# A change to a kernel

A Trainium2 kernel in raw Bass. Each change is traced through the code before it is run; then its result is given, and at the end why.

## The inputs

From the reference program:

~~~python
D_MODEL = 2048
BATCH = 1
SEQ = 256
DEPTH = 1
DEC_BATCH = 8
DEC_SEQ = 4
PAST_LEN = 1024
PAGE_SIZE = 128
MIX_WIDTH = D_MODEL
A_WIDTH = MIX_WIDTH // 2
A_GROUPS = 8
A_CH = A_WIDTH // A_GROUPS
A_CHUNK = 128
B_WIDTH = MIX_WIDTH - A_WIDTH
B_HEADS = 8
B_HEAD_DIM = B_WIDTH // B_HEADS
B_KV_HEADS = 2
B_GQA = B_HEADS // B_KV_HEADS
IDX_HEADS = 16
IDX_DIM = 64
TOPK_MAX = 256
Q_BLOCK = 128
REL_BUCKETS = 32
REL_MAX_DIST = 128
MEM_LEN = 256
MEM_HEADS = 4
MEM_HEAD_DIM = 128
MEM_WIDTH = MEM_HEADS * MEM_HEAD_DIM
N_GROUPS = 4
EXPERTS_PER_GROUP = 4
N_EXPERTS = N_GROUPS * EXPERTS_PER_GROUP
TOP_K_IN_GROUP = 2
EXPERT_FF = 512
EPS = 1e-6
IN_SIZES = (A_WIDTH, A_WIDTH, B_HEADS * B_HEAD_DIM, B_KV_HEADS * B_HEAD_DIM, B_KV_HEADS * B_HEAD_DIM, IDX_HEADS * IDX_DIM, IDX_DIM, IDX_HEADS)
IN_COLS = 2 * A_WIDTH + B_HEADS * B_HEAD_DIM + 2 * B_KV_HEADS * B_HEAD_DIM + IDX_HEADS * IDX_DIM + IDX_DIM + IDX_HEADS
kernel_name = 'hymba_gmlp_dsa_hmoe_decode_step'
~~~

The reference program's inputs, by name, type and shape:

~~~text
x_prompt: float32 [1, 256, 2048]
x_sample: float32 [8, 4, 2048]
cache_k: float32 [1, 80, 128, 2, 128]
cache_v: float32 [1, 80, 128, 2, 128]
cache_idx_k: float32 [1, 80, 128, 64]
cache_mem_k: float32 [1, 8, 256, 4, 128]
cache_mem_v: float32 [1, 8, 256, 4, 128]
page_table: int32 [8, 8]
mem_prompt: float32 [1, 256, 2048]
norm_mix: float32 [1, 2048]
w_in: float32 [1, 2048, 4688]
a_vnorm: float32 [1, 8, 128]
a_ws: float32 [1, 8, 128, 128]
a_b: float32 [1, 8, 128]
b_qnorm: float32 [1, 128]
b_knorm: float32 [1, 128]
rel_bias: float32 [32, 8]
w_out: float32 [1, 2048, 2048]
norm_mem: float32 [1, 2048]
mem_wq: float32 [1, 2048, 512]
mem_wk: float32 [1, 2048, 512]
mem_wv: float32 [1, 2048, 512]
mem_qnorm: float32 [1, 128]
mem_knorm: float32 [1, 128]
mem_wo: float32 [1, 512, 2048]
norm_ffn: float32 [1, 2048]
w_group: float32 [1, 2048, 4]
b_group: float32 [1, 4]
w_router: float32 [1, 2048, 16]
b_router: float32 [1, 16]
w_gate: float32 [1, 16, 2048, 512]
w_up: float32 [1, 16, 2048, 512]
w_down: float32 [1, 16, 512, 2048]
~~~

## The kernel

This version passes the check below. Parts that the changes do not touch are left out, as marked.

~~~python
import numpy as np
import concourse.bass as bass
from concourse import mybir
from contextlib import ExitStack
F32 = mybir.dt.float32
I32 = mybir.dt.int32
U32 = mybir.dt.uint32
ALU = mybir.AluOpType
ACT = mybir.ActivationFunctionType
AX = mybir.AxisListType
D = 2048
T = 256
NB, NS = 8, 4
R = NB * NS
NT = T + R
# ... lines 16 to 22 left out
NEXP, FF = 16, 512
CAP = 64
NOVF = 8
STRIP = 32
NLIGHT = 5
NEARLY = 2
NFIXED = 2
NFULL = NEXP - NLIGHT
PSTAR = NFULL - 1 + NEARLY
NBK = NFULL + (NLIGHT + 1) // 2
BSTAR = PSTAR - NEARLY // 2
NBLK = NBK + NOVF
EMPTY = 512
BIG = 1.0e30
TAKEN = -3.0e38
SCALE = 128.0 ** -0.5
ROWS = (128, 128, R)
CHUNKS = (9, 7, 8, 6, 4, 5, 2, 3, 0, 1)
TOPK_STEP = 9
# ... lines 42 to 48 stand in the diff
CONST_COLS["iota_t"] = (NCONST, NT)
BUCKET_COLS = NKEY + 384
def t5_bucket(dist):
    d = np.maximum(dist, 0)
    ratio = np.log(np.maximum(d, 1).astype(np.float32) / np.float32(16)) / np.float32(np.log(8.0))
    large = np.minimum(16 + (ratio * np.float32(16)).astype(np.int32), 31)
    return np.where(d < 16, d, large)
def shape_constants():
    c = np.zeros((128, NCONST + NT), np.float32)
    def put(name, a):
        at, w = CONST_COLS[name]
        c[:a.shape[0], at:at + w] = a
# ... lines 61 to 69 left out
    put("pick", np.concatenate([np.tile(np.eye(32, dtype=np.float32), (1, 8)), pick]))
# ... lines 71 to 74 left out
    r, s = np.ogrid[0:32, 0:4]
    put("newcausal", np.where(s <= r % 4, 0, -BIG).astype(np.float32))
    r, h, q = np.ogrid[0:128, 0:8, 0:4]
    put("relmask", ((r // 32 == q) & (h >= 0)).astype(np.float32).reshape(128, 32))
    put("tok", (p + 128 * np.arange(3)[None, :] - EMPTY).astype(np.float32))
    put("sub", (p % 16).astype(np.float32))
    put("page", (p // 16 == np.arange(8)[None, :]).astype(np.float32))
    put("iota_e", np.broadcast_to(np.arange(16), (128, 16)).astype(np.float32))
    put("iota_b", np.broadcast_to(np.arange(8), (128, 8)).astype(np.float32))
# ... lines 84 to 89 stand in the diff
        bu = t5_bucket(PAST + qq - np.arange(NKEY))
        bk[qq * 32 + bu, np.arange(NKEY)] = 1
    bu = t5_bucket(255 - np.arange(384))
    bk[bu, NKEY + np.arange(384)] = 1
    return c, bk
def decode_step(nc, consts, buckets, x_prompt, x_sample, cache_k, cache_v, cache_idx_k, cache_mem_k,
# ... lines 96 to 100 left out
    with ctx:
# ... lines 102 to 114 left out
        def early(w):
            at = cursor[0]
# ... lines 117 to 134 left out
        X = sb("X", 6144)
        hx = X[:, :].rearrange("p (t d) -> p t d", t=3)
# ... lines 137 to 145 left out
        C_ = NC[:, KT * NT:2 * KT * NT]
        mixT = C_[:, :].rearrange("p (k t) -> p k t", k=KT)
        memT = C_[:, 0:4096].rearrange("p (k t) -> p k t", k=KT)
        XNN = sb("XNN", 4400 + 2048)
        XN = XNN[:, 0:4400]
# ... lines 151 to 161 left out
        natS = sb("natS", 256)
        SQ = sb("SQ", 1024)
# ... lines 164 to 174 left out
        small = sb("small", 512)
        ids = sb("ids", 128, I32)
# ... lines 177 to 183 left out
        def cc(name, rows=128):
            at, w = CONST_COLS[name]
            return cst[0:rows, at:at + w]
        ident = cc("ident")
        PS = ctx.enter_context(nc.psum_tensor("PS", [128, 8, 512], F32))
# ... lines 189 to 192 left out
        def S(name):
            if name not in sems:
                sems[name] = ctx.enter_context(nc.semaphore(name))
            return sems[name]
# ... lines 197 to 199 left out
        ITEMS = [("in", c, win_v[:, :, c * 512:min(c * 512 + 512, w_in.shape[2])]) for c in CHUNKS[:6]]
# ... lines 201 to 205 left out
        NITEM = len(ITEMS)
# ... lines 207 to 234 left out
        RAW_ITEMS = (("in", 9), ("in", 7), ("in", 8))
# ... lines 236 to 324 left out
        gain_x = gcol[:, 48:64].rearrange("p (h i) -> p i h", h=2).unsqueeze(3).broadcast_to([128, 8, 2, CAP])
        sg, hid = C_[:, 2560:3072], C_[:, 3072:3584]
        hT = C_[:, 3584:3840].rearrange("p (f r) -> p f r", f=4)
        hTs = C_[:, 4416:4416 + 4 * STRIP].rearrange("p (f r) -> p f r", f=4)
        sg_star, hid_star = SQ[:, 0:256], SQ[:, 256:512]
        ysb = XN[:, 0:2048].rearrange("p (b x) -> p b x", b=2)
        tabS = sb("tabS", NBLK, U32)
        tabF = small[:, 256:256 + 3 * NBLK]
# ... lines 333 to 345 stand in the diff
            return p if p < NFULL - 1 else NFULL - 1 + (p - NFULL + 1) // 2 if p < PSTAR else BSTAR + (p - PSTAR) // 2 + (p > PSTAR)
        def hidden_of(p):
            return p + 1 + (p > PSTAR)
        def strips_before(p):
            return 2 * (p - NFULL + 1)
# ... lines 351 to 357 stand in the diff
        row_hot = SQ[:, 0:6 * CAP].rearrange("p (n r) -> p n r", n=6)
        hot0, rank0, passed0 = natS[:, 64:256].rearrange("p (t r) -> p t r", t=3), natS[:, 24:27], natS[:, 28:31]
        blk_tab = SQ[:, 6 * CAP:6 * (CAP + 3 * NBLK)].rearrange("p (n b) -> p n b", n=6)
        blk_tok, blk_wgt, blk_rs = (blk_tab[:, :, NBLK * i:NBLK * (i + 1)] for i in range(3))
        blk_hot = SQ[:, 6 * CAP + 18 * NBLK:6 * CAP + 24 * NBLK].rearrange("p (n b) -> p n b", n=6)
        MU = len(UNITS)
        UNITS_M = [(t, h, 256) for t in range(2) for h in range(4)]
        NLOT = NEXP * NL
# ... lines 366 to 372 stand in the diff
            v = route[:, r_at[0]:r_at[0] + w]
            r_at[0] += w
            return v if len(shape) == 1 else v.rearrange("p (t n) -> p t n", t=shape[0])
# ... lines 376 to 380 left out
        lower = SQ[:, 6 * CAP:6 * CAP + 256].rearrange("p (e f) -> p e f", e=16)
# ... lines 382 to 399 left out
        def item_normed(eng, n):
            done = [m for m in range(NITEM) if ITEMS[m][0] not in ("mv", "out", "mq") and ITEMS[m][:2] not in RAW_ITEMS]
            eng.wait_ge(S("normed"), done.index(n) + 1)
        def item_out(eng, n):
            if n in FOLDED:
                eng.wait_ge(S("misc_free"), groups_through(("fold", n)))
            else:
                eng.wait_ge(S("acc_out"), n + 1)
        def bc(ap, axis, shape):
            return ap.unsqueeze(axis).broadcast_to(shape)
        @block.sync
        def _(sp):
            for t in range(2):
                sp.dma_start(hx[:, t, :], x_prompt[0, t * 128:(t + 1) * 128, :]).then_inc(S(f"x_in{t}"), 16)
            sp.dma_start(hx[0:R, 2, :], x_sample.rearrange("b s d -> (b s) d")).then_inc(S("x_in2"), 16)
            n = 0
            for kind, c, wv in ITEMS + [("wo", c, wo_v[:, :, c * 512:(c + 1) * 512]) for c in range(4)]:
                if (kind, c) == ("out", 2):
                    rw = routeW.rearrange("p (k n) -> p k n", k=KT)
                    sp.wait_ge(S("routew_zero"), 1)
                    for cols, w in ((rw[:, :, 0:4], w_group), (rw[:, :, 4:20], w_router)):
                        sp.dma_start(cols, w[0].rearrange("(k p) n -> p k n", p=128)).then_inc(S("routew_in"), 16)
                    for cols, b in ((routeB[:, 0:4], b_group), (routeB[:, 4:20], b_router)):
                        sp.dma_start(cols, bass.AP(b.tensor, 0, [[0, 128], [1, b.shape[1]]])).then_inc(S("routew_in"), 16)
                if n == 0:
                    sp.dma_start(W80, wv).then_inc(S("w80_in"), 16)
                    n = 4
                    continue
                for q in range(4 if kind != "wo" else 1):
                    if n >= 2 * NSLOT:
                        sp.wait_ge(S("ring_free"), n - NSLOT + 1)
# ... lines 431 to 433 left out
                    if n == 9:
                        sp.wait_ge(S("x_laid_v"), 4)
                        sp.wait_ge(S("x_laid_a"), 8)
                        sp.dma_start(xts, C_).then_inc(S("xT_saved"), 16)
                        for t in range(2):
                            sp.dma_start(memX[:, t, :], mem_prompt[0, t * 128:(t + 1) * 128, :]).then_inc(S(f"mem_in{t}"), 16)
            sp.wait_ge(S("stored_in6"), 16 * 5)
            for e in range(NEXP):
                expert = e
                if e == NFIXED:
                    sp.wait_ge(S("hot_ready"), 3)
                if e >= NFIXED:
                    expert = sp.value_load(ids_order[:, e:e + 1], min_val=0, max_val=NEXP - 1)
                for i, (wv, part) in enumerate(LOTS):
                    lot = NL * e + i
                    sp.wait_ge(S("moe_free"), lot + 1)
                    if lot == 4:
                        sp.wait_ge(S("stored_mv0"), 16)
                    sp.dma_start(ring_at[lot % NRING], lot_of(wv, expert, part)).then_inc(S(f"moe_in{lot % NRING}"), 16)
            sp.wait_ge(S("route_ready"), 1)
            nov = sp.value_load(ids_nov, min_val=0, max_val=NOVF)
            sp.wait_ge(S("moe_free"), FREED)
            with sp.Fori(0, NOVF) as b:
                with sp.If(b < nov):
                    e = sp.value_load(ids[0:1, bass.ds(b + 91, 1)], min_val=0, max_val=NEXP - 1)
# ... lines 459 to 471 stand in the diff
            pool.wait_ge(S("misc_ready"), groups_through("memory_rows"))
            ik = cache_idx_k[0].rearrange("n (i r) d -> (n i) (r d)", r=8)
            ck = cache_k[0].rearrange("n (i r) c d -> (n i) (r c d)", r=8)
            cv = cache_v[0].rearrange("n (i r) c d -> (n i) (r c d)", r=8)
            def gather(out, table, b, done):
                nc.gpsimd.indirect_dma_start(out, None, table, bass.IndirectOffsetOnAxis(ap=gidx[:, b:b + 1], axis=0))\
                    .then_inc(S(done), 16)
# ... lines 479 to 512 left out
            for t in range(3):
                pool.wait_ge(S("row_out"), 4 * t + 4)
                pool.dma_start(nsc[t * 128:t * 128 + ROWS[t], :], hx[0:ROWS[t], t, :]).then_inc(S("n_out"), 16)
# ... lines 516 to 518 left out
            def block_rows(b, buf, done):
                nc.gpsimd.indirect_dma_start(xg[:, buf, :], None, nsc.rearrange("t (h d) -> (t h) d", h=2),
                                             bass.IndirectOffsetOnAxis(ap=tabS[:, b:b + 1], axis=0),
                                             bounds_check=2 * NT - 1, oob_is_err=False).then_inc(S(done), 16)
            for b in range(1, NBK):
                if b >= 2:
                    pool.wait_ge(S("xt_ready"), b - 1)
                block_rows(b, b % 2, f"xg_in{b % 2}")
            pool.wait_ge(S("route_ready"), 1)
            nov = pool.value_load(ids_nov, min_val=0, max_val=NOVF)
            for b in range(NOVF):
# ... lines 530 to 535 stand in the diff
            ring_n, misc = [0], [0]
            def acc(n, t):
                return PS[:, strip_bank(n) if t == 2 else 3 * (n % 2) + t, :]
            def first_rows():
# ... lines 540 to 563 left out
            def strips(lhs, q, n, ws, width, st, sp_):
# ... lines 565 to 606 left out
            def fold(n):
# ... lines 608 to 625 left out
            def done(last):
# ... lines 627 to 655 left out
            def index_pair(i):
# ... lines 657 to 660 left out
                banks = (group(), group())
# ... lines 662 to 681 left out
            def index_raw(j):
                pe.wait_ge(S("misc_free"), groups_through(("keys", 2 * j + 1)))
                banks = (group(), group())
# ... lines 685 to 915 left out
            for q in range(4):
                next_slot()
                pe.wait_ge(S("h_laid"), 4 * q + 4)
                for h in range(4):
# ... lines 920 to 927 left out
                    if (q, h) == (1, 2):
# ... lines 929 to 934 left out
                        mm(PS[:, 5, 2:2 + R], cc("ones"), sq_tmp[:, T:NT], start=False, stop=True).then_inc(S("h_sums"), 1)
# ... lines 936 to 1075 left out
            for x in range(2):
                for t in range(3):
                    for half in range(2):
                        at = half * 1024 + x * 512
                        last = mm(PS[64 * half:64 * half + 64, 2 + x, :], hot0[0:ROWS[t], t, :], hx[0:ROWS[t], t, at:at + 512],
                                  start=t == 0, stop=t == 2)
                last.then_inc(S("route_sum"), 1)
            keep_clock(1)
            def rows_t(k):
                for i in range(8):
# ... lines 1086 to 1094 stand in the diff
                                  ysb[rows, k, 512 * x:512 * x + 512], start=True, stop=True)
                    else:
                        for x in range(2):
                            last = mm(PS[32 * x:32 * x + 32, banks + half, :], slot_w[rows, k, T:NT],
                                      ysb[rows, k, 512 * x:512 * x + 512], start=True, stop=True)
                return last
            def combine_step(k, s):
                if s == 0:
                    if k < NFULL - 1:
# ... lines 1104 to 1114 stand in the diff
                pe.wait_ge(S("comb_free"), b * NCOMB_OV + (NCOMB_IN + s))
                for half in range(2):
                    rows = slice(64 * half, 64 * half + 64)
                    last = mm(PS[:, 6 + half, :], slot_w[rows, 0, TOKENS[s // 2]:TOKENS[s // 2] + 128],
                              ysb[rows, 0, 512 * (s % 2):512 * (s % 2) + 512], start=True, stop=True)
                last.then_inc(S("comb"), 1)
            def lots_of(landed, g):
                return [landed(2 * g + half).rearrange("p (k n) -> p k n", k=8) for half in range(2)]
# ... lines 1123 to 1153 left out
            def light_gate_up(x, sub, landed, between):
                for kt in range(KT):
                    if kt % 3 == 2:
                        between(kt // 3)
                    if kt % 8 == 0:
                        weights = lots_of(landed, kt // 8)
                    for c, last in enumerate(strip_products(x, sub, 2, weights, kt)):
                        if kt % 8 == 7 and c % 2:
                            last.then_inc(S("moe_free"), 1)
            def strip_hidden_t(src):
                for f in range(4):
                    for c in range(2):
                        rows = slice(64 + 32 * c, 96 + 32 * c)
# ... lines 1167 to 1183 stand in the diff
                    last = put(PS[:, bank, 64 * f:64 * f + 64], hid[64:128, f:FF:4], cst[64:128, 64:128])
                return last
            def down_products(bank, w, f):
                for x in range(2):
# ... lines 1188 to 1199 left out
            def star_down(landed):
                for q in range(2):
                    w = landed(4 + q).rearrange("p (f n) -> p f n", f=2)
                    for f in range(2 * q, 2 * q + 2):
                        down_products(4, w, f)
# ... lines 1205 to 1215 stand in the diff
                    lot = NL * p + i
                    pe.wait_ge(S(f"moe_in{lot % NRING}"), 16 * (lot // NRING + 1))
                    return ring_at[lot % NRING]
                return landed
# ... lines 1220 to 1226 left out
            block_rows_t(0)
            keep_clock(1)
            def tables(s):
# ... lines 1230 to 1238 stand in the diff
                if p == PSTAR:
                    pe.wait_ge(S("xt_laid"), BSTAR + 2)
                    star_gate_up(lots_at(p), gap(p))
                    pe.wait_ge(S("hidden"), PSTAR + 1)
                    hidden_t(2).then_inc(S("ht_ready"), 1)
                    combine_step(COMBINED_IN[p], 4)
                    pe.wait_ge(S("hidden"), PSTAR + 2)
                    strip_hidden_t(hid_star).then_inc(S("ht_ready"), 1)
                    pe.wait_ge(S("ht_laid"), PSTAR + 2)
# ... lines 1248 to 1250 left out
                if p < NFULL - 1:
# ... lines 1252 to 1254 left out
                    pe.wait_ge(S("hidden"), p + 1)
                    hidden_t().then_inc(S("ht_ready"), 1)
                    if p:
                        combine_step(p - 1, 4)
                    pe.wait_ge(S("ht_laid"), p + 1)
                    if p:
# ... lines 1261 to 1266 stand in the diff
                    block_rows_t(b + 1)
                pe.wait_ge(S("hidden"), hidden_of(p))
# ... lines 1269 to 1279 stand in the diff
                            with pe.If(o < nov):
                                def landed(i):
                                    lots = len(range(SPARE[i], NLOT, NRING))
# ... lines 1283 to 1286 left out
                                pe.wait_ge(S("xt_laid"), o + (NBK + 1))
                                gate_up(landed, lambda s: None)
                                pe.wait_ge(S("hidden"), o + (NEXP + 2))
                                hidden_t(2).then_inc(S("ht_ready"), 1)
                                pe.wait_ge(S("ht_laid"), o + (NEXP + 2))
                                down(landed, 0)
# ... lines 1293 to 1313 stand in the diff
            own = Chain(act, "act_step")
            misc = [0]
            act.dma_start(ident, consts[:, 0:128]).then_inc(S("ident_in"), 16)
            for i, g in enumerate((norm_mix, norm_mem, norm_ffn, norm_mix)):
# ... lines 1318 to 1320 left out
            def row_squares():
                for t in range(2):
# ... lines 1323 to 1325 left out
                    A(nT_[:, 0:D], hx[:, t, :], ACT.Square, accum_out=xss[:, t:t + 1]).then_inc(S("rowsq"), 1)
                for t in range(1, 3):
                    for q in range(4):
                        act.wait_ge(S("xr_ready"), 4 * t + q + 1)
                        rows = PS[:, (4 * t + q) % 8, :].rearrange("p (k t) -> p k t", k=4)[:, :, 0:ROWS[t]]
                        A(xT[:, 4 * q:4 * q + 4, t * 128:t * 128 + ROWS[t]], rows, ACT.Copy).then_inc(S("x_laid_a"), 1)
# ... lines 1332 to 1494 left out
            act.dma_start(relR, bass.AP(rel_bias.tensor, 0, [[0, 4], [8, 32], [1, 8]])).then_inc(S("rel_in"), 16)
            act.dma_start(ids[:, 16:80], bass.AP(page_table.tensor, 0, [[0, 128], [1, NB * NPAGE]])).then_inc(S("pt_in"), 16)
# ... lines 1497 to 1501 left out
            def bias_tables():
                bank = take()
                own(A(TOEP[0:8, :], bank[0:8, 0:384], ACT.Copy))
                A(biasSm[0:R, 1024:NKEY], bank[0:R, 384:388], ACT.Copy).then_inc(S("misc_free"), 1)
# ... lines 1506 to 1510 left out
            for i, g in ((0, b_qnorm), (1, b_knorm), (3, mem_knorm)):
                act.dma_start(gh[:, 128 * i:128 * i + 128], bass.AP(g.tensor, 0, [[0, 128], [1, 128]])).then_inc(S("gh_in"), 16)
            act.dma_start(gav[:, :], bass.AP(a_vnorm.tensor, 0, [[0, 128], [1, 1024]])).then_inc(S("gh_in"), 16)
            for j in range(4):
                act.dma_start(gavS[32 * j:32 * j + 32, :].rearrange("p (c d) -> p c d", c=2),
                              bass.AP(a_vnorm.tensor, 128 * j, [[0, 32], [512, 2], [1, 128]])).then_inc(S("gh_in"), 16)
            for c in range(2):
                for j in range(4):
                    act.dma_start(abS[32 * j:32 * j + 32, c:c + 1],
                                  bass.AP(a_b.tensor, 512 * c + 128 * j, [[0, 8], [1, 4], [1, 1]])).then_inc(S("ws_in"), 16)
                    act.dma_start(wsS[32 * j:32 * j + 32, 4 * c:4 * c + 4],
                                  bass.AP(a_ws.tensor, (4 * c + j) * 128 * 128, [[0, 8], [128, 4], [1, 4]])).then_inc(S("ws_in"), 16)
# ... lines 1523 to 1525 left out
            for n in range(N_OUT):
# ... lines 1527 to 1546 left out
                if n == 6:
                    act.wait_ge(S("toep_out"), 16)
                    act.dma_start(biasT, bass.AP(toep.tensor, 127, [[384, 128], [128 * 385, 8], [1, 256]])).then_inc(S("biasT_in"), 16)
# ... lines 1550 to 1566 left out
            for x in range(2):
# ... lines 1568 to 1571 left out
                for part in range(3):
# ... lines 1573 to 1575 left out
                    else:
                        A(PTs[0:R, x, 1024:1152], PS[0:R, 6 + g % 2, 0:128], ACT.Copy).then_inc(S("kt_free"), 1)
# ... lines 1578 to 1589 left out
            for k in range(KT):
                act.wait_ge(S("h_add"), k + 1)
                A(nT[:, k, :], hT1[:, k, :], ACT.Copy, scale=gcol[:, 16 + k:17 + k]).then_inc(S("h_laid"), 1)
# ... lines 1593 to 1609 left out
            for u in range(len(UNITS_M) + 4):
                if u < len(UNITS_M):
                    t, h, _ = UNITS_M[u]
                    act.wait_ge(S("unit_max"), MU + u + 1)
                    A(SQv[:, u % 4, :], PS[:, u % 2, 0:256], ACT.Exp, bias=st_neg[:, u % 4:u % 4 + 1],
                      scale=q_rs[:, 4 * t + h:4 * t + h + 1], accum_out=st_sum[:, u % 4:u % 4 + 1]).then_inc(S("unit_exp"), 1)
# ... lines 1616 to 1644 left out
            for k in range(KT):
                act.wait_ge(S("h_add"), KT + k + 1)
                A(nT2[:, k, :], hT2[:, k, :], ACT.Copy, scale=gcol[:, 32 + k:33 + k]).then_inc(S("h_laid"), 1)
# ... lines 1648 to 1650 left out
            def rows_out(g):
                t, q = g // 4, g % 4
                act.wait_ge(S("row_turned"), g + 1)
                A(hx[0:ROWS[t], t, 512 * q:512 * q + 512], PS[0:ROWS[t], q, :], ACT.Copy).then_inc(S("row_out"), 1)
# ... lines 1655 to 1662 left out
            def full_silu(p):
                at = 2 * NBLK + block_of(p)
                act.wait_ge(S("moe_free"), NL * p + NRING + 4)
                A(sg[64:128, :], PS[0:64, 2, :], ACT.Silu, scale=tabF[0:64, at:at + 1]).then_inc(S("silu"), 1)
# ... lines 1667 to 1669 left out
            def strip_hidden(n):
                act.wait_ge(S("ht_ready"), n)
                A(hTs, PS[:, 3, 0:4 * STRIP].rearrange("p (f r) -> p f r", f=4), ACT.Copy).then_inc(S("ht_laid"), 1)
            def strip_rows(b, sub, bank):
                act.wait_ge(S("comb"), NCOMB * (b - 1))
                for x in range(2):
                    last = A(ysb[64 + STRIP * sub:64 + STRIP * sub + STRIP, b % 2, 512 * x:512 * x + 512],
                             PS[64 + 32 * x:96 + 32 * x, bank, :], ACT.Copy)
                last.then_inc(S("y_strips"), 1)
            for p in range(NEXP):
                b, sub = block_of(p), sub_of(p)
# ... lines 1681 to 1683 left out
                elif p == PSTAR:
                    full_silu(p)
                    A(sg_star[64:128, :], PS[0:64, 3, 0:256], ACT.Silu,
                      scale=strips[0:64, 0, BSTAR + 2 - NFULL:BSTAR + 3 - NFULL]).then_inc(S("silu"), 1)
# ... lines 1688 to 1691 left out
                else:
                    act.wait_ge(S("moe_free"), NL * p + NRING + 4)
                    A(sg[64:128, 0:256], PS[0:64, 2, 0:256], ACT.Silu,
                      scale=strips[0:64, sub, b + 1 - NFULL:b + 2 - NFULL]).then_inc(S("silu"), 1)
                    strip_hidden(hidden_of(p))
                    if p < NEXP - 1:
                        act.wait_ge(S("moe_free"), NL * p + NRING + NL)
                        strip_rows(b, sub, 4 + sub)
            act.wait_ge(S("route_ready"), 1)
            nov = act.value_load(ids_nov, min_val=0, max_val=NOVF)
            with act.Fori(0, NOVF) as b:
                with act.If(b < nov):
                    act.wait_ge(S("moe_free"), b * NL + (FREED + 4))
                    act.wait_ge(S("ov_rs"), b + 1)
                    A(sg[64:128, :], PS[0:64, 2, :], ACT.Silu, scale=over_rs[0:64, :]).then_inc(S("silu"), 1)
# ... lines 1707 to 1713 stand in the diff
        def _(dve):
            V = nc.vector
            own = Chain(dve, "dve_step")
            V.memset(small[:, 160:166], 1.0).then_inc(S("x_cleared"), 1)
            own(V.memset(ones_row, 1.0))
            TT, TS, STT = V.tensor_tensor, V.tensor_scalar, V.scalar_tensor_tensor
            def rsqrt(y, x, total, scale, a):
                own(TS(x, total, scale, EPS, ALU.mult, ALU.add))
# ... lines 1722 to 1727 left out
            def first_rows():
# ... lines 1729 to 1749 left out
                for k in range(KT):
                    STT(nT[:, k, :], xT[:, k, :], gcol[:, k:k + 1], PS[:, 6, 0:NT], ALU.mult, ALU.mult).then_inc(S("n_laid"), 1)
# ... lines 1752 to 1764 left out
            def norm_item(n):
# ... lines 1766 to 1768 left out
                row = natS[:, b * 128:b * 128 + 128]
                if kind == "in" and c in (4, 5):
# ... lines 1771 to 1773 left out
                    group_norm(row.unsqueeze(1), 0, 1, gain.unsqueeze(1)).then_inc(S("normed"), 1)
# ... lines 1775 to 1777 left out
                elif c == 6:
# ... lines 1779 to 1782 left out
                    group_norm(row.unsqueeze(1), 0, 1, gain.unsqueeze(1)).then_inc(S("normed"), 1)
# ... lines 1784 to 1795 left out
                else:
                    dve.wait_ge(S("misc_free"), groups_through(("spatial", 0)))
                    own(TT(nat[:, b, :, :], nat[:, b, :, :], vn[:, :, c * 512:c * 512 + 512], ALU.mult))
                    TT(row, row, vnS[:, c, :], ALU.mult).then_inc(S("normed"), 1)
# ... lines 1800 to 1811 left out
            TS(gidx, gsum[:, 0:8], 16.0, cc("sub"), ALU.mult, ALU.add).then_inc(S("gidx_ready"), 1)
            dve.wait_ge(S("rel_in"), 16)
            TT(relX.rearrange("p (h q) -> p h q", h=8), bc(relR, 2, [128, 8, 4]),
               cc("relmask").rearrange("p (h q) -> p h q", h=8), ALU.mult).then_inc(S("rel_ready"), 1)
# ... lines 1816 to 1824 left out
            TT(Wz[:, 0:128].rearrange("p (j r) -> p j r", j=4), bc(wiM, 1, [128, 4, 32]),
               cc("wmask").rearrange("p (j r) -> p j r", j=4), ALU.mult).then_inc(S("wz_ready"), 1)
# ... lines 1827 to 1853 left out
            TT(workS[0:R, PAST:NKEY], PS[64:64 + R, 2, 0:NS], cc("newcausal", R), ALU.add).then_inc(S("scoreS"), 1)
# ... lines 1855 to 1865 left out
            TT(wsN, wsN, bc(cc("tril"), 1, [128, 8, 128]), ALU.mult).then_inc(S("ws_masked"), 1)
            dve.wait_ge(S("biasT_in"), 16)
            def own_unit(u):
# ... lines 1869 to 1879 left out
                TS(buf, buf, st_inv[:, u % 4:u % 4 + 1], None, ALU.mult).then_inc(S("unit_normed"), 1)
# ... lines 1881 to 1898 left out
            TT(maskS[:, PAST:NKEY], maskS[:, PAST:NKEY], cc("newcausal", R), ALU.add).then_inc(S("topkS"), 1)
# ... lines 1900 to 1911 left out
            def sample_probs(x):
# ... lines 1913 to 1915 left out
                TT(PN[:, x * 32:x * 32 + 32].rearrange("p (b s) -> p b s", b=8), bc(PB[:, x, PAST:NKEY], 1, [128, 8, 4]),
                   cc("newmask")[:, x * 32:x * 32 + 32].rearrange("p (b s) -> p b s", b=8), ALU.mult).then_inc(S("s_probs"), 1)
# ... lines 1918 to 1951 left out
            for h in range(4):
                dve.wait_ge(S("q_squared"), h + 1)
                TS(mqTv[:, h, :], PS[:, h, 0:NT], qcol, None, ALU.mult).then_inc(S("q_laid"), 1)
# ... lines 1955 to 1975 left out
            def mem_sample_norm():
                dve.wait_ge(S("m_exp"), 1)
                own(V.reciprocal(rx[:, 2:3], rx[:, 1:2]))
                TS(PBm, PBm, rx[:, 2:3], None, ALU.mult).then_inc(S("m_probs"), 1)
            for u in range(len(UNITS_M) + 1):
                if u < len(UNITS_M):
# ... lines 1982 to 1985 left out
                    at = slice(u % 4, u % 4 + 1)
# ... lines 1987 to 1992 left out
                if v >= 0:
                    at = slice(v % 4, v % 4 + 1)
                    dve.wait_ge(S("unit_exp"), MU + v + 1)
                    own(V.reciprocal(st_inv[:, at], st_sum[:, at]))
                    TS(SQv[:, v % 4, :], SQv[:, v % 4, :], st_inv[:, at], None, ALU.mult).then_inc(S("unit_normed"), 1)
# ... lines 1998 to 2034 left out
            chosen(AS[0:R, 2:3, :], slice(2, 3), R, 1.0, ALU.is_le).then_inc(S("picked"), 1)
# ... lines 2036 to 2052 left out
            TT(hot0, bc(cc("iota_r"), 1, [128, 3, CAP]), bc(rank0, 2, [128, 3, CAP]), ALU.is_equal).then_inc(S("hot_ready"), 1)
# ... lines 2054 to 2100 left out
            TT(blk_wgt, blk_hot, bc(w_tok, 2, [128, 6, NBLK]), ALU.mult).then_inc(S("hot_ready"), 1)
# ... lines 2102 to 2108 left out
            TS(tabS[:, :], PS[:, 7, 0:NBLK], 2.0, cc("half"), ALU.mult, ALU.add).then_inc(S("tab_ready"), 1)
            V.tensor_copy(tabF, PS[:, 7, 0:3 * NBLK]).then_inc(S("tab_ready"), 1)
# ... lines 2111 to 2114 left out
            def add_rows(s, banks=6):
                t, x = s // 2, s % 2
                if s < 4:
                    out = hx[:, t, :].rearrange("p (h x c) -> p h x c", h=2, x=2)[:, :, x, :]
                    return TT(out, out, PS[:, banks:banks + 2, :], ALU.add)
                for x in range(2):
                    out = hx[0:R, 2, :].rearrange("p (h x c) -> p h x c", h=2, x=2)[:, :, x, :]
                    last = TT(out, out, PS[32 * x:32 * x + 32, banks:banks + 2, :], ALU.add)
                return last
            def combined(k, steps):
# ... lines 2125 to 2130 stand in the diff
            own(TT(lo, bc(under[0:1, :], 1, [1, 8, 16]), bc(cc("iota_b", 1), 2, [1, 8, 16]), ALU.is_le))
            own(TT(hi, bc(upto[0:1, :], 1, [1, 8, 16]), bc(cc("iota_b", 1), 2, [1, 8, 16]), ALU.is_gt))
            own(TT(lo, lo, hi, ALU.mult))
            own(TT(lo, lo, bc(cc("iota_e", 1), 1, [1, 8, 16]), ALU.mult))
            own(V.tensor_reduce(r_own, lo, AXX, ALU.add))
            V.tensor_copy(ids_exp, r_own).then_inc(S("route_ready"), 1)
            for sub in range(2):
                for c in range(4):
# ... lines 2139 to 2144 stand in the diff
                dve.wait_ge(S("silu"), p + 1)
                at = 2 * NBLK + block_of(p)
                STT(hid[64:128, :], PS[64:128, 2, :], tabF[64:128, at:at + 1], sg[64:128, :],
                    ALU.mult, ALU.mult).then_inc(S("hidden"), 1)
            def full_rows(p):
                dve.wait_ge(S("moe_free"), NL * p + NRING + NL)
                V.tensor_copy(ysb[:, block_of(p) % 2, :], PSF[:, 2048:3072]).then_inc(S("y_out_psum"), 1)
            def strip_rows(b, sub, bank):
                for x in range(2):
                    last = V.tensor_copy(ysb[STRIP * sub:STRIP * sub + STRIP, b % 2, 512 * x:512 * x + 512],
                                         PS[32 * x:32 * x + 32, bank, :])
                last.then_inc(S("y_strips"), 1)
            def next_rows(b, x):
                dve.wait_ge(S("xt_ready"), b + 1)
                lay_rows(x).then_inc(S("xt_laid"), 1)
# ... lines 2160 to 2167 stand in the diff
                    if p:
                        combined(p - 1, (4,))
                    next_rows(p + 1, XT)
                    full_rows(p)
                elif p == PSTAR:
                    full_hidden(p)
                    dve.wait_ge(S("silu"), PSTAR + 2)
                    STT(hid_star[64:128, :], PS[64:128, 3, 0:256], strips[64:128, 0, BSTAR + 2 - NFULL:BSTAR + 3 - NFULL],
                        sg_star[64:128, :], ALU.mult, ALU.mult).then_inc(S("hidden"), 1)
                    combined(COMBINED_IN[p], (4,))
                    full_rows(p)
# ... lines 2179 to 2191 stand in the diff
                        strip_rows(b, sub, 4 + sub)
            nov = dve.value_load(ids_nov, min_val=0, max_val=NOVF)
            with dve.Fori(0, NOVF) as b:
                with dve.If(b < nov):
                    dve.wait_ge(S("xt_ready"), b + (NBK + 1))
                    lay_rows().then_inc(S("xt_laid"), 1)
                    slot_weights(0, tabF[:, bass.ds(b + NBK, 1)], tabF[:, bass.ds(b + (NBLK + NBK), 1)])
                    TS(over_rs, cc("ones")[:, 0:1], tabF[:, bass.ds(b + (2 * NBLK + NBK), 1)], None, ALU.mult).then_inc(S("ov_rs"), 1)
                    dve.wait_ge(S("silu"), b + (NEXP + 2))
                    STT(hid[64:128, :], PS[64:128, 2, :], over_rs[64:128, :], sg[64:128, :], ALU.mult, ALU.mult)\
                        .then_inc(S("hidden"), 1)
                    dve.wait_ge(S("moe_free"), b * NL + (FREED + NL))
                    V.tensor_copy(ysb[:, 0, :], PSF[:, 0:1024]).then_inc(S("y_out_psum"), 1)
                    for s in range(NCOMB_OV):
                        dve.wait_ge(S("comb"), b * NCOMB_OV + (NCOMB_IN + s + 1))
                        if s < 4:
                            last = add_rows(s)
                        else:
# ... lines 2210 to 2222 stand in the diff
        'b_group', 'w_router', 'b_router', 'w_gate', 'w_up', 'w_down']
_OUTS = [(1, T, D), (NB, NS, D), (1, 1, T, 2, 128), (1, 1, T, 2, 128), (1, 1, T, 64), (1, 1, 256, 4, 128),
         (1, 1, 256, 4, 128), (1, NB, NS, 2, 128), (1, NB, NS, 2, 128), (1, NB, NS, 64), (1, NB, NS, 8, 128)]
# ... lines 2226 to 2242 left out
~~~

## The check

Each version is built for the chip and then run in the instruction-level simulator with its race detector on. The run must end, and the outputs must be finite and agree with the reference within bounds. A version can fail by a data race, a semaphore race, a deadlock, NaN or inf, wrong values, a read of memory that it has not written, or a refusal by the build. The simulator fills memory that was never written with NaN and refuses most reads of bytes that still belong to an earlier tile. The race detector takes semaphore waits and drains, with what follows from them, as order. Queue order serves between TensorE's matmuls and transposes, except in the row-tile case below; on another engine it does not order a compute instruction's write after an earlier compute instruction's read, whatever the distance. It also counts as data races, when nothing orders them, two engines on one PSUM bank and 32-partition quadrant, reads included; two matmuls from different row tiles of one tiling mode into one bank and quadrant; and two Pool instructions in which different Q7 cores both read or both write the same 16 partitions, the cores being counted from each operand's start partition. A wait on an engine's compute instruction covers its earlier compute instructions. Most reads of SBUF or PSUM bytes last written under another tensor's name are refused, padding included.

## Change 1, to the kernel above

~~~diff
--- before.py
+++ after.py
@@ -42,7 +42,7 @@
 CONST_COLS, _at = {}, 0
 for _name, _w in (("ident", 128), ("tril", 128), ("rank", 128), ("ones", 128), ("causal", 128),
                   ("blk", 128), ("pick", 256), ("wmask", 128), ("newmask", 64), ("newcausal", 4),
-                  ("relmask", 32), ("tok", 3), ("sub", 1), ("page", 8), ("iota_e", 16), ("iota_b", 8), ("fold", 32), ("iota_r", 64), ("half", 1)):
+                  ("relmask", 32), ("tok", 3), ("sub", 1), ("page", 8), ("iota_e", 16), ("iota_b", 8), ("fold", 32), ("iota_r", 64), ("half", 1), ("quad", 1)):
     CONST_COLS[_name] = (_at, _w)
     _at += _w
 NCONST = _at
@@ -84,6 +84,7 @@
     put("iota_r", np.broadcast_to(np.arange(64), (128, 64)).astype(np.float32))
     put("iota_t", np.broadcast_to(np.arange(NT) - EMPTY, (128, NT)).astype(np.float32))
     put("half", ((p >= 64) + 2 * EMPTY).astype(np.float32))
+    put("quad", (p // 32 + 4 * EMPTY).astype(np.float32))
     put("fold", (p % 32 == np.arange(32)[None, :]).astype(np.float32))
     bk = np.zeros((128, BUCKET_COLS), np.float32)
     for qq in range(4):
@@ -333,13 +334,17 @@
         rnk, s32, l32, later = (small[:, 352 + 16 * i:368 + 16 * i] for i in range(4))
         strips = small[:, 416:424].rearrange("p (s b) -> p s b", s=2)
         over_rs = small[:, 490:491]
+        last_tab, last_at, last_out = small[:, 424:427], small[:, 428:429], small[:, 430:431]
+        last_hots = natS[:, 64:256].rearrange("p (i t r) -> p i t r", i=2, t=3)
+        last_hot = last_hots[:, 0, :, :]
+        last_rows = XN[:, 0:512]
+        ids_prompt, ids_sample = ids[:, 114:115], ids[:, 115:116]
         iota_t = gh[:, 0:NT]
         slot_w = C_[:, 3840:3840 + 2 * NT].rearrange("p (b t) -> p b t", b=2)
         NCOMB, NCOMB_OV = 5, 6
         KEYS_WITH_Q = 9
         TOKENS = (0, 128, NT - 128)
         ROW0 = NBK * CAP
-        LAST = [(t, x) for t in range(3) for x in range(2)]
         def sub_of(p):
             return p % 2
         def block_of(p):
@@ -351,7 +356,7 @@
         def rows_of(b):
             return XT2 if b == BSTAR + 1 else XT
         COMBINED_IN = {p: p - 1 for p in range(1, NFULL)}
-        COMBINED_IN.update({PSTAR: BSTAR - 1, PSTAR + 1: BSTAR, PSTAR + 2: BSTAR + 1})
+        COMBINED_IN.update({PSTAR: BSTAR - 1, PSTAR + 1: BSTAR, PSTAR + 2: BSTAR + 1, NEXP - 1: NBK - 1})
         ids_nov, ids_exp = ids[0:1, 90:91], ids[0:1, 91:91 + NOVF]
         ids_order = ids[0:1, 16:32]
         ids_slot, ids_blk = ids[:, 80:86], ids[:, 108:114]
@@ -366,7 +371,7 @@
         HELD = [(NLOT - 2 + i) % NRING for i in range(2)]
         SPARE = [i for i in range(NRING) if i not in HELD][:NL]
         FREED = NLOT + NRING - 2
-        NCOMB_IN = NCOMB * (NBK - 1)
+        NCOMB_IN = NCOMB * NBK
         r_at = [0]
         def r(*shape):
             w = int(np.prod(shape))
@@ -459,13 +464,11 @@
                     for i, (wv, part) in enumerate(LOTS):
                         sp.wait_ge(S("moe_free"), b * NL + (FREED - NL + i + 1))
                         sp.dma_start(ring_at[SPARE[i]], lot_of(wv, e, part)).then_inc(S(f"moe_in{SPARE[i]}"), 16)
-            for n, (t, x) in enumerate(LAST):
-                sp.wait_ge(S("y_ready"), n + 1)
-                y, row = (y_prompt, t * 128) if t < 2 else (y_sample, 0)
-                sp.dma_start(bass.AP(y.tensor, row * D + 512 * x, [[D, ROWS[t]], [1024, 2], [1, 512]]),
-                             hx[0:ROWS[t], t, :].rearrange("p (h x c) -> p h x c", h=2, x=2)[:, :, x, :])\
-                    .then_inc(S("y_stored"), 16)
-            sp.wait_ge(S("y_stored"), 16 * len(LAST))
+            sp.wait_ge(S("rows_final"), 1)
+            for t in range(3):
+                y = y_prompt[0, t * 128:(t + 1) * 128, :] if t < 2 else y_sample.rearrange("b s d -> (b s) d")
+                sp.dma_start(y, hx[0:ROWS[t], t, :]).then_inc(S("y_stored"), 16)
+            sp.wait_ge(S("y_stored"), 48)
         @block.gpsimd
         def _(pool):
             pool.wait_ge(S("gidx_ready"), 1)
@@ -530,6 +533,14 @@
                 with pool.If(nov > b):
                     pool.wait_ge(S("xt_ready"), NBK + b)
                     block_rows(NBK + b, 1, "ov_x")
+            pool.wait_ge(S("last_ids"), 1)
+            pool.wait_ge(S("y_stored"), 48)
+            pool.wait_ge(S("last_rows"), 2)
+            for y, at, rows in ((y_prompt[0].rearrange("t (c n) -> (t c) n", c=4), ids_prompt, 4 * T),
+                                (y_sample.rearrange("b s (c n) -> (b s c) n", c=4), ids_sample, 4 * R)):
+                nc.gpsimd.indirect_dma_start(y, bass.IndirectOffsetOnAxis(ap=at, axis=0), last_rows, None,
+                                             bounds_check=rows - 1, oob_is_err=False).then_inc(S("y_put"), 16)
+            pool.wait_ge(S("y_put"), 32)
         @block.tensor
         def _(pe):
             mm, tr = nc.tensor.matmul, nc.tensor.transpose
@@ -1086,9 +1097,9 @@
                     put = tr if i else mm
                     last = put(PS[:, i // 4, (i % 4) * 128:(i % 4) * 128 + 128], xg[:, k, i:D // 2:8], ident)
                 return last
-            def combine(k, s, banks):
+            def combine(k, s, banks, height=64):
                 for half in range(2):
-                    rows = slice(64 * half, 64 * half + 64)
+                    rows = slice(64 * half, 64 * half + height)
                     if s < 4:
                         t, x = s // 2, s % 2
                         last = mm(PS[:, banks + half, :], slot_w[rows, k, 128 * t:128 * t + 128],
@@ -1104,11 +1115,19 @@
                         pe.wait_ge(S("y_out_psum"), k + 1)
                     elif k == BSTAR:
                         pe.wait_ge(S("y_out_psum"), NFULL)
+                    elif k < NBK - 1:
+                        pe.wait_ge(S("y_strips"), 4 * (k - NFULL + 2 - (k > BSTAR)))
                     else:
-                        pe.wait_ge(S("y_strips"), 4 * (k - NFULL + 2 - (k > BSTAR)))
+                        pe.wait_ge(S("y_strips"), 2 * NLIGHT)
                 if NCOMB * k + s:
                     pe.wait_ge(S("comb_free"), NCOMB * k + s)
-                combine(k % 2, s, 6).then_inc(S("comb"), 1)
+                combine(k % 2, s, 6, 64 if k < NBK - 1 else STRIP).then_inc(S("comb"), 1)
+            def last_base():
+                pe.wait_ge(S("last_ids"), 1)
+                for t in range(3):
+                    for c in range(4):
+                        mm(PS[32 * c:32 * c + 32, 5, :], last_hot[0:ROWS[t], t, :], hx[0:ROWS[t], t, 512 * c:512 * c + 512],
+                           start=t == 0, stop=False)
             def combine_over(b, s):
                 if s == 0:
                     pe.wait_ge(S("y_out_psum"), b + (NFULL + 1))
@@ -1167,17 +1186,11 @@
                         last = mm(PS[64 * c:64 * c + 64, 3, STRIP * f:STRIP * f + STRIP], src[rows, f:256:4], cst[rows, rows],
                                   start=True, stop=True)
                 return last
-            def strip_down(bank, w, f):
+            def strip_down(bank, w, f, add=False):
                 for c in range(4):
                     last = mm(PS[32 * c:32 * c + 32, bank, :], hTs[:, f, :], w[:, f % 2, 512 * c:512 * c + 512],
-                              start=f == 0, stop=f == 3)
+                              start=f == 0 and not add, stop=f == 3)
                 return last
-            def last_combine(t, x, banks):
-                for half in range(2):
-                    rows = slice(64 * half, 64 * half + 64)
-                    last = mm(PS[0:ROWS[t], banks + half, :], slot_w[rows, (NBK - 1) % 2, t * 128:t * 128 + ROWS[t]],
-                              ysb[rows, (NBK - 1) % 2, 512 * x:512 * x + 512], start=True, stop=True)
-                last.then_inc(S("last_comb"), 1)
             def hidden_t(bank=3):
                 for f in range(4):
                     put = tr if f else mm
@@ -1205,11 +1218,11 @@
                     for f in range(2 * q, 2 * q + 2):
                         last = strip_down(1, w, f)
                     last.then_inc(S("moe_free"), 1)
-            def light_down(bank, landed, done):
+            def light_down(bank, landed, done, add=False):
                 for q in range(2):
                     w = landed(4 + q).rearrange("p (f n) -> p f n", f=2)
                     for f in range(2 * q, 2 * q + 2):
-                        last = strip_down(bank, w, f)
+                        last = strip_down(bank, w, f, add)
                     done(last, q)
             def lots_at(p):
                 def landed(i):
@@ -1230,9 +1243,17 @@
                 if s == 2:
                     pe.wait_ge(S("hot_ready"), 2)
                     slot_table(7, 0, 3 * NBLK).then_inc(S("route_sum"), 1)
+            def last_gap(s):
+                if s == 0:
+                    combine_step(NBK - 1, 4)
+                if s == 2:
+                    pe.wait_ge(S("comb_free"), NCOMB_IN)
+                    last_base()
             def gap(p):
                 if p == 0:
                     return tables
+                if p == NEXP - 1:
+                    return last_gap
                 return lambda s: combine_step(COMBINED_IN[p], s) if p in COMBINED_IN and s < 4 else None
             for p in range(NEXP):
                 b, sub = block_of(p), sub_of(p)
@@ -1261,6 +1282,9 @@
                         pe.wait_ge(S("y_out_psum"), p)
                     down(lots_at(p), between=(lambda: None) if p else (lambda: block_rows_t(1)))
                     continue
+                if p == NEXP - 1:
+                    for x in range(4):
+                        combine_step(NBK - 1, x)
                 light_gate_up(rows_of(b), sub, lots_at(p), gap(p))
                 if sub and b + 1 < NBK:
                     pe.wait_ge(S("y_strips"), strips_before(p))
@@ -1269,11 +1293,10 @@
                 strip_hidden_t(hid).then_inc(S("ht_ready"), 1)
                 if b + 1 == BSTAR and sub:
                     block_rows_t(BSTAR + 1)
-                if p in COMBINED_IN:
+                if p in COMBINED_IN and p < NEXP - 1:
                     combine_step(COMBINED_IN[p], 4)
                 if p == NEXP - 1:
                     pe.wait_ge(S("route_ready"), 1)
-                    pe.wait_ge(S("comb_free"), NCOMB_IN)
                     nov = pe.value_load(ids_nov, min_val=0, max_val=NOVF)
                     with pe.If(nov > 0):
                         with pe.Fori(0, NOVF) as o:
@@ -1293,21 +1316,12 @@
                                 for s in range(NCOMB_OV):
                                     combine_over(o, s)
                                 pe.wait_ge(S("comb_free"), o * NCOMB_OV + (NCOMB_IN + NCOMB_OV))
+                        last_base()
                 pe.wait_ge(S("ht_laid"), hidden_of(p))
                 if p < NEXP - 1:
                     light_down(4 + sub, lots_at(p), lambda last, q: last.then_inc(S("moe_free"), 1))
                 else:
-                    light_down(4 + sub, lots_at(p), lambda last, q: last.then_inc(S("y_last"), 1))
-            pe.wait_ge(S("y_strips"), 2 * (NLIGHT + 1))
-            for n, (t, x) in enumerate(LAST[:4]):
-                last_combine(t, x, 2 * n)
-            pe.wait_ge(S("y_ready"), 1)
-            for half in range(2):
-                rows = slice(64 * half, 64 * half + 64)
-                for x in range(2):
-                    last = mm(PS[32 * x:32 * x + 32, half, :], slot_w[rows, (NBK - 1) % 2, T:NT],
-                              ysb[rows, (NBK - 1) % 2, 512 * x:512 * x + 512], start=True, stop=True)
-            last.then_inc(S("last_comb"), 1)
+                    light_down(4 + sub, lots_at(p), lambda last, q: last.then_inc(S("y_last"), 1), add=True)
         @block.scalar
         def _(act):
             A = nc.scalar.activation
@@ -1707,7 +1721,7 @@
                     act.wait_ge(S("ht_ready"), b + (NEXP + 2))
                     A(hT, PS[:, 2, 0:256].rearrange("p (f r) -> p f r", f=4), ACT.Copy).then_inc(S("ht_laid"), 1)
             act.wait_ge(S("y_last"), 2)
-            strip_rows(NBK - 1, 1, 5)
+            A(last_rows[:, 256:512], PS[:, 5, 256:512], ACT.Copy).then_inc(S("last_rows"), 1)
             for name, count in stored:
                 act.wait_ge(S(name), count)
         @block.vector
@@ -2125,6 +2139,10 @@
                 for s in steps:
                     dve.wait_ge(S("comb"), NCOMB * k + s + 1)
                     add_rows(s).then_inc(S("comb_free"), 1)
+            for i in range(2):
+                own(TT(last_hots[:, i, :, :], row_hot[:, 3 * i:3 * i + 3, CAP - STRIP:CAP],
+                       bc(blk_hot[:, 3 * i:3 * i + 3, NBK - 1], 2, [128, 3, STRIP]), ALU.mult))
+            own(TT(last_hot, last_hot, last_hots[:, 1, :, :], ALU.add))
             own(TT(upto, under, extra, ALU.add))
             own(V.tensor_copy(ids_nov, upto[0:1, 15:16]))
             lo, hi = (ob.rearrange("p (b e) -> p b e", b=8) for ob in (own_lo, own_hi))
@@ -2139,6 +2157,15 @@
                     rows = 64 * (c // 2) + STRIP * sub
                     V.tensor_copy(strips[32 * c:32 * c + 32, sub, :],
                                   tabF[rows:rows + STRIP, 2 * NBLK + NFULL - 1:2 * NBLK + NBK])
+            for c in range(4):
+                rows = 64 * (c // 2) + STRIP
+                last = V.tensor_copy(last_tab[32 * c:32 * c + 32, :], tabF[rows:rows + STRIP, NBK - 1:3 * NBLK:NBLK])
+                own(last)
+            own(TT(last_tab[:, 2:3], last_tab[:, 2:3], last_tab[:, 1:2], ALU.mult))
+            own(TS(last_at, last_tab[:, 0:1], 4.0, cc("quad"), ALU.mult, ALU.add))
+            own(V.tensor_copy(ids_prompt, last_at))
+            own(TS(last_out, last_at, 4.0 * T, 8192.0, ALU.is_lt, ALU.mult))
+            STT(ids_sample, last_at, -4.0 * T, last_out, ALU.add, ALU.add).then_inc(S("last_ids"), 1)
             def block_weights(b):
                 slot_weights(b % 2, tabF[:, b:b + 1], tabF[:, NBLK + b:NBLK + b + 1])
             def full_hidden(p):
@@ -2160,8 +2187,8 @@
             for p in range(NEXP):
                 b, sub = block_of(p), sub_of(p)
                 if p in COMBINED_IN:
-                    combined(COMBINED_IN[p], range(4))
-                if p < NFULL - 1 or p == PSTAR or sub:
+                    combined(COMBINED_IN[p], range(4 if p < NEXP - 1 else 5))
+                if p < NFULL - 1 or p == PSTAR or p == NEXP - 2 or sub and b < NBK - 1:
                     block_weights(b)
                 if p < NFULL - 1:
                     full_hidden(p)
@@ -2179,13 +2206,14 @@
                     strip_rows(BSTAR + 1, 0, 1)
                 else:
                     dve.wait_ge(S("silu"), hidden_of(p))
-                    STT(hid[64:128, 0:256], PS[64:128, 2, 0:256], strips[64:128, sub, b + 1 - NFULL:b + 2 - NFULL],
-                        sg[64:128, 0:256], ALU.mult, ALU.mult).then_inc(S("hidden"), 1)
+                    scale = strips[64:128, sub, b + 1 - NFULL:b + 2 - NFULL] if p < NEXP - 1 else last_tab[64:128, 2:3]
+                    STT(hid[64:128, 0:256], PS[64:128, 2, 0:256], scale, sg[64:128, 0:256], ALU.mult, ALU.mult)\
+                        .then_inc(S("hidden"), 1)
                     if sub and b + 1 < NBK:
                         next_rows(b + 1, rows_of(b + 1))
                     if sub and b + 1 == BSTAR:
                         next_rows(BSTAR + 1, XT2)
-                    if p in COMBINED_IN:
+                    if p in COMBINED_IN and p < NEXP - 1:
                         combined(COMBINED_IN[p], (4,))
                     if p < NEXP - 1:
                         dve.wait_ge(S("moe_free"), NL * p + NRING + NL)
@@ -2210,13 +2238,12 @@
                             out = hx[0:R, 2, :].rearrange("p (h x c) -> p h x c", h=2, x=2)[:, :, s - 4, :]
                             last = TT(out, out, PS[96:128, 6:8, :], ALU.add)
                         last.then_inc(S("comb_free"), 1)
+                    dve.wait_ge(S("comb_free"), b * NCOMB_OV + (NCOMB_IN + NCOMB_OV))
+                    own(V.tensor_copy(last_out, last_at))
+            dve.wait_ge(S("comb_free"), NCOMB_IN)
+            V.tensor_copy(last_out, last_at).then_inc(S("rows_final"), 1)
             dve.wait_ge(S("y_last"), 2)
-            strip_rows(NBK - 1, 1, 5)
-            for n, (t, x) in enumerate(LAST):
-                dve.wait_ge(S("last_comb"), min(n, 4) + 1)
-                out = hx[0:ROWS[t], t, :].rearrange("p (h x c) -> p h x c", h=2, x=2)[:, :, x, :]
-                rows = PS[:, 2 * n:2 * n + 2, :] if t < 2 else PS[32 * x:32 * x + 32, 0:2, :]
-                TT(out, out, rows, ALU.add).then_inc(S("y_ready"), 1)
+            V.tensor_copy(last_rows[:, 0:256], PS[:, 5, 0:256]).then_inc(S("last_rows"), 1)
 _INS = ['x_prompt', 'x_sample', 'cache_k', 'cache_v', 'cache_idx_k', 'cache_mem_k', 'cache_mem_v', 'page_table',
         'mem_prompt', 'norm_mix', 'w_in', 'a_vnorm', 'a_ws', 'a_b', 'b_qnorm', 'b_knorm', 'rel_bias', 'w_out',
         'norm_mem', 'mem_wq', 'mem_wk', 'mem_wv', 'mem_qnorm', 'mem_knorm', 'mem_wo', 'norm_ffn', 'w_group',
~~~

### Trace

1. The diff in order.
 - `CONST_COLS` gains `quad`, one column, with its `put`.
 - New views: `last_tab`, `last_at` and `last_out` in `small` 424 to 430, `last_hots` over `natS[:, 64:256]`, `last_rows = XN[:, 0:512]`, and `ids` 114 and 115. `LAST` goes.
 - `COMBINED_IN` gains 15: 13, and `NCOMB_IN` goes from 65 to 70.
 - SP stores all of `hx` after `rows_final`, on `y_stored` 48.
 - Pool scatters `last_rows` into both y tensors, on `y_put`.
 - PE: `combine` takes a height, block 13 waits `y_strips` 10, and `last_base` writes bank 5. `last_gap` is new, `strip_down` gains `add`, and the tail combine goes.
 - ACT copies half of bank 5.
 - DVE builds the hots, table and ids, moves `block_weights(13)` to p=14, runs `combined(13)` at p=15, increments `rows_final` and copies the other half of bank 5.

2. Constants. NFULL=11, PSTAR=12, NBK=14, BSTAR=11, NBLK=22. Blocks: p=10,11 give 10, p=12 gives 11, p=13 gives 12, p=14,15 give 13. NCONST goes from 1385 to 1386, so `cst`, if sized by it, grows 4 bytes. `quad` sits below NCONST, beside `half`.

3. Are the indices right? `NBK-1:3*NBLK:NBLK` gives columns 13, 35, 57 (token, weight, rs), a width of 3 that matches `last_tab`. Source rows are 32..63 for c=0,1 and 96..127 for c=2,3, the sub 1 slots. An occupied slot gives 4*(tok-512)+2048+c = 4*tok+c. An empty slot gives 2048+c, beyond 1023. For samples, tok 256..287 gives 0..127 after -1024, prompt rows go to 7168 and up, and empties to 1024 and up. Both bounds hold, and the four-chunk view of y matches c. Tokens within one expert are distinct, so no destination repeats. This closes.

4. Is `natS[:, 64:256]` still being read as `hot0`? PE reads `hot0` in the `route_sum` matmuls. DVE writes `last_hots` after its reads of bank 7 for `tabS` and `tabF`, which come from PE's later `slot_table`. The DVE wait for it is left out, but those reads need it. The order of the six planes (pick by tile) is also left out. The hots are finished before `last_ids`, on which `last_base` waits. Nothing printed contradicts them.

5. Does block 13's early combine deadlock? `y_strips` is raised twice per strip, by DVE and ACT, for p=10, 11, the star strip, 13 and 14: 10 = `2 * NLIGHT`. For s=0 PE waits `comb_free` 65, which DVE reaches with `combined(12, (4,))` at p=14. PE issues steps 0 to 3 before `light_gate_up` and step 4 in `last_gap(0)`. DVE runs `range(5)` before waiting for `silu`, giving `comb_free` 70. At kt=8, s=2, PE waits for 70, which is reachable. No cycle.

6. Is `slot_w` buffer 1 free at p=14? Its last reader is combine 11, step 4, and DVE has seen later `comb` values in `combined(12, range(4))`. PE sees the new weights through `y_strips` 10, raised later by DVE. Height 32 reads rows 0..31 and 64..95, the filled sub 0 rows. The two halves write banks 6 and 7, so different row tiles do not share a bank. This closes.

7. Does the accumulation in bank 5 survive? `last_base` starts each quadrant c at t=0 and adds t=1, 2. The Trainium skill's PSUM page states that `first_mm` clears one bank by the quadrants written, so the four c groups are independent. `strip_down(..., add=True)` has start False for f=0. Printed matmuls between them use banks 2 and 3, with overflow at 0, 1, 2, 6, 7. With overflow, `last_base()` runs again after the loop with start True on the final `hx`. Bank 5 readers from p=13 are covered by `y_strips` 10. The scaling also fits: the second factor becomes rs times weight, while silu keeps rs.

8. Is `hx` stable for the SP store, and y for the scatter? DVE increments `rows_final` after `comb_free` 70, and each overflow pass waits `b*6+76`. SP waits `rows_final`. Pool waits `y_stored` 48, the full total of three DMAs, before scattering. The `own` inside DVE's `Fori` counts one static step; its body is left out, and with no overflow it never runs. No later printed `own` depends on it.

9. Who touches `last_rows`? It is ysb buffer 0, whose readers are combine 12 and the overflow combines. These precede `y_last` on PE, and both writers wait for `y_last` 2. The column ranges are disjoint, and Pool waits `last_rows` 2. The SBUF side closes.

10. How is bank 5 read at the end? ACT runs `act.wait_ge(S("y_last"), 2)` and then `A(last_rows[:, 256:512], PS[:, 5, 256:512], ACT.Copy)`. DVE runs `dve.wait_ge(S("y_last"), 2)` and then `V.tensor_copy(last_rows[:, 0:256], PS[:, 5, 0:256])`. Both cover partitions 0..127 of bank 5, all four quadrants. Is one ordered after the other? Each waits only for PE; each increments `last_rows`, and neither waits on it. DVE's preceding copy raises `rows_final`, which only SP awaits.

11. Does a column split separate them? The Trainium skill's PSUM page states that collisions go by bank and 32-partition quadrant, ScalarE read with VectorE read included, even at disjoint columns. The replaced strip copies split the bank by partition: DVE read `PS[32 * x:32 * x + 32, bank, :]` (quadrants 0, 1) and ACT read `PS[64 + 32 * x:96 + 32 * x, bank, :]` (quadrants 2, 3). The new pair shares all four quadrants. The conflict stands on every schedule, with or without overflow.

12. Weighing. Indices, counts, `slot_w` timing and, without overflow, the bank 5 accumulation hold on the printed lines. The loop `own` and the plane order rest on left-out lines. The unordered ACT and DVE reads of bank 5 are certain. The forecast is that the race detector reports a PSUM bank conflict between the two final copies.

Verdict before the run: it fails with a data race (chance of passing: 4 in 100).

### Result

The version failed with a data race.

~~~text
PsumBankConflict: PSUM bank conflict (core 0): Activation READ(PS) and the earlier DVE READ(PS) both use PSUM bank 5, partitions 0-31, and nothing orders them: the earlier instruction is DVE instruction #929 and engine Activation is only synchronized with DVE instructions through #927.
Prior Instruction I-7985 : DVE TensorCopy wait:S[y_last]>=2 out=[dt.float32@XNN_set:[[6448, 128], [1, 256]]] in=[dt.float32@PS_set+2560:[[4096, 128], [1, 256]]]  update:S[last_rows]++1
Current Instruction I-6028 : ACT Activation wait:S[y_last]>=2 out=[dt.float32@XNN_set+256:[[6448, 128], [1, 256]]] in=[dt.float32@PS_set+2816:[[4096, 128], [1, 256]], 0, 1, 0] func=ActivationFunctionType.Copy  update:S[last_rows]++1
~~~

## Trying a fix

Steps 10 and 11 found it: DVE #929 is the `last_rows[:, 0:256]` copy, ACT is synchronized with DVE only through #927, and offsets 2560 and 2816 are bank 5's two column halves. A repair can separate the readers by quadrant, which keeps both unordered copies.

~~~diff
--- before.py
+++ after.py
@@ -1722,5 +1722,5 @@
                     A(hT, PS[:, 2, 0:256].rearrange("p (f r) -> p f r", f=4), ACT.Copy).then_inc(S("ht_laid"), 1)
             act.wait_ge(S("y_last"), 2)
-            A(last_rows[:, 256:512], PS[:, 5, 256:512], ACT.Copy).then_inc(S("last_rows"), 1)
+            A(last_rows[64:128, :], PS[64:128, 5, :], ACT.Copy).then_inc(S("last_rows"), 1)
             for name, count in stored:
                 act.wait_ge(S(name), count)
@@ -2244,5 +2244,5 @@
             V.tensor_copy(last_out, last_at).then_inc(S("rows_final"), 1)
             dve.wait_ge(S("y_last"), 2)
-            V.tensor_copy(last_rows[:, 0:256], PS[:, 5, 0:256]).then_inc(S("last_rows"), 1)
+            V.tensor_copy(last_rows[0:64, :], PS[0:64, 5, :]).then_inc(S("last_rows"), 1)
 _INS = ['x_prompt', 'x_sample', 'cache_k', 'cache_v', 'cache_idx_k', 'cache_mem_k', 'cache_mem_v', 'page_table',
         'mem_prompt', 'norm_mix', 'w_in', 'a_vnorm', 'a_ws', 'a_b', 'b_qnorm', 'b_knorm', 'rel_bias', 'w_out',
~~~

DVE now reads quadrants 0 and 1 and ACT quadrants 2 and 3, so no bank and quadrant is shared. The two writes still fill `last_rows` without overlap, both follow `y_last` 2, and the count of 2 that Pool awaits stays. The remaining risk is a fault the stop hid, in the scatters or in the accumulated values. The printed indices and waits speak against one, though the plane order rests on left-out lines. Chance of passing: 84 in 100.

The patched version passed the check.

The run confirms the cure in the simulator; the patched version was not run on a chip. ACT and DVE now share no quadrant of bank 5, and no order was added. The split by quadrant was not the only possible repair: a wait of one copy on the other would also have removed the conflict. Both copies stay, each engine still copies half of bank 5, and the scatter and the accumulation are kept, so nothing of the change is given up. The pass does not show whether the `Fori` body ran.

## Why change 1 failed

The deciding rule is stated by the check and by the Trainium skill's PSUM page: a conflict goes by bank and 32-partition quadrant, two reads included. Before the change, the `strip_rows` pair split the bank by partition, which kept DVE and ACT in different quadrants without any wait between them.

A chip can be harmed too. The PSUM page measured ScalarE read with VectorE read, disjoint columns included, as `PSUM_COLLISION` with mostly wrong data when the streams overlap, and one semaphore releases both here.

The trace in hindsight. Steps 10 and 11 decided it, with the old partition split named as the contrast.



Steps 4 and 8 rested on left-out lines: the plane order of `row_hot` and `blk_hot`, and the body of `Chain`. The patched version keeps both the hot construction and the `own` inside the `Fori`, and passes. That settles the first doubt in the simulator as far as the checked inputs reach. Whether the loop body was entered is not shown, so the second doubt stays open for a run with overflow.

To carry over. When a change leaves two engines' accesses to one PSUM bank with no order between them, check that their partition ranges share no 32-partition quadrant, or order one after the other; disjoint columns do not separate even two reads.
